# A change to a kernel

A Trainium2 kernel in raw Bass. Each change is traced through the code before it is run; then its result is given, and at the end why.

## The inputs

From the reference program:

~~~python
D_MODEL = 2048
BATCH = 1
SEQ = 128
DEPTH = 1
DEC_BATCH = 1
DEC_SEQ = 512
PAST_LEN = 128
GRID_W = 64
N_MOD = 6
EPS = 1e-6
GLA_HEADS = 4
GLA_DK = D_MODEL // 16
GLA_DV = D_MODEL // 8
GLA_KW = GLA_HEADS * GLA_DK
GLA_VW = GLA_HEADS * GLA_DV
GLA_RANK = 16
GLA_TAU = 16.0
GLA_CHUNK = 64
SWA_HEADS = 16
SWA_KV_HEADS = 4
SWA_GROUP = SWA_HEADS // SWA_KV_HEADS
SWA_HEAD_DIM = 64
SWA_QW = SWA_HEADS * SWA_HEAD_DIM
SWA_KVW = SWA_KV_HEADS * SWA_HEAD_DIM
WINDOW = 128
SWA_BLOCK = 128
ROPE_BASE = 10000.0
N_EXPERTS = 16
EXPERT_FF = D_MODEL // 2
CAPACITY_FACTOR = 2
IN_WIDTHS = (GLA_KW, GLA_KW, GLA_VW, GLA_VW, GLA_RANK, GLA_RANK, SWA_QW, SWA_KVW, SWA_KVW, D_MODEL, D_MODEL)
IN_DIM = 2 * GLA_KW + 2 * GLA_VW + 2 * GLA_RANK + SWA_QW + 2 * SWA_KVW + 2 * D_MODEL
kernel_name = 'hybrid_gla_swa_ec_diffusion_step'
~~~

The reference program's inputs, by name, type and shape:

~~~text
x_prompt: float32 [1, 128, 2048]
x_sample: float32 [1, 512, 2048]
state_gla_fwd: float32 [1, 1, 4, 128, 256]
state_gla_bwd: float32 [1, 1, 4, 128, 256]
cache_k: float32 [1, 1, 128, 4, 64]
cache_v: float32 [1, 1, 128, 4, 64]
c: float32 [1, 2048]
c_ctx: float32 [2048]
w_mod: float32 [1, 2048, 12288]
b_mod: float32 [1, 12288]
g_norm1: float32 [1, 2048]
w_in: float32 [1, 2048, 8736]
w_dec_f: float32 [1, 16, 512]
b_dec_f: float32 [1, 512]
w_dec_b: float32 [1, 16, 512]
b_dec_b: float32 [1, 512]
g_gla: float32 [1, 1024]
attn_sink: float32 [1, 16]
w_branch_a: float32 [1, 1024, 2048]
w_branch_b: float32 [1, 1024, 2048]
w_out: float32 [1, 2048, 2048]
g_norm2: float32 [1, 2048]
w_router: float32 [1, 2048, 16]
w_exp_gate: float32 [1, 16, 2048, 1024]
w_exp_up: float32 [1, 16, 2048, 1024]
w_exp_down: float32 [1, 16, 1024, 2048]
g_final: float32 [2048]
~~~

## The kernel

This version passes the check below. Parts that the changes do not touch are left out, as marked.

~~~python
from contextlib import ExitStack
import numpy as np
import concourse.bass as bass
from concourse import mybir
F32 = mybir.dt.float32
F32R = mybir.dt.float32r
I32 = mybir.dt.int32
U32 = mybir.dt.uint32
ALU = mybir.AluOpType
ACT = mybir.ActivationFunctionType
AX = mybir.AxisListType
ds = bass.ds
P = 128
D = 2048
KT = D // P
LAT, CTX = 512, 128
TOK = LAT + CTX
NT = TOK // P
EPS = 1e-6
BANK = 512
GH, GK, GV, RANK = 4, 128, 256, 16
TAU = 16.0
CH = 64
NCH = TOK // CH
LCH = LAT // CH
SH, SKV, HD = 16, 4, 64
GRP = SH // SKV
NE, FF = 16, 1024
# ... lines 29 to 32 left out
COL_GV = 2 * GH * GK
COL_GR = COL_GV + GH * GV
COL_GA = COL_GR + GH * GV
COL_SQ = COL_GA + 2 * RANK
COL_SKV = COL_SQ + SH * HD
COL_GATE_A = COL_SKV + 2 * SKV * HD
COL_GATE_B = COL_GATE_A + D
GA_TILES = 3
SLOTS = 4
# ... lines 42 to 50 stand in the diff
def mod_place(m):
# ... lines 52 to 57 left out
ESLOTS = 8
# ... lines 59 to 62 left out
SP = 4
AHEAD = 3
P_A = 0
P_GATE = P_A + 9 * KT
P_OUT = P_GATE + 4 * 48
MOD_ROWS = [[r for r in range(48) if 3 + 24 * (r // 24) + r % 24 * 21 // 24 == k] for k in range(48)]
# ... lines 69 to 77 stand in the diff
    c = np.zeros((P, C_END), np.float32)
    i = np.arange(P)
    c[:, C_ID:C_ID + P] = np.eye(P)
# ... lines 81 to 84 left out
    before = np.where(i[None, :] >= i[:, None], 0.0, -1e30)
    after = np.where(i[None, :] <= i[:, None], 0.0, -1e30)
# ... lines 87 to 89 left out
    npair = HD // 4
    inv = (np.float32(10000.0) ** (-np.arange(npair, dtype=np.float32) / np.float32(npair))).astype(np.float32)
    tok = np.arange(LAT)
    d = i % HD
# ... lines 94 to 107 stand in the diff
TILE_AT = ({4: 0, 0: 1, 1: 2, 2: 3, 3: 4}, {4: 0, 3: 1, 2: 2, 1: 3, 0: 4})
class Chain:
    def __init__(self, eng, sem):
        self.eng, self.sem, self.base, self.n = eng, sem, 0, 0
    def step(self, ins):
        ins.then_inc(self.sem, 1)
        self.n += 1
        self.eng.wait_ge(self.sem, self.base + self.n)
# ... lines 116 to 123 left out
def build(nc, T):
    w_mod = T["w_mod"][0].rearrange("(k p) n -> p k n", p=P)
    w_in = T["w_in"][0].rearrange("(k p) n -> p k n", p=P)
# ... lines 127 to 136 left out
    mod_dram = nc.dram_tensor("mod_rows", [2, 6 * D], F32, kind="Internal").ap()
# ... lines 138 to 140 left out
    def row_bcast(row, n=P):
        return row.partition_broadcast(n)
    with ExitStack() as ctx:
        def sb(name, shape, dt=F32):
            return ctx.enter_context(nc.sbuf_tensor(name, shape, dt))
        def sem(name):
            return ctx.enter_context(nc.semaphore(name))
        ps = ctx.enter_context(nc.psum_tensor("ps", [P, 8, BANK], F32))
        cst = sb("cst", [P, C_END])
        ring = sb("ring", [P, SLOTS, SLOT])
        hT = sb("hT", [P, KT, TOK])
        ar_at = nc.sbuf_base
        ar = sb("ar", [P, 30288])
        modc = sb("modc", [P, BANK])
        cond32 = sb("cond32", [P, KT, 32])
# ... lines 156 to 160 left out
        aff = sb("aff", [P, 1, NT + 1, 16])
# ... lines 162 to 166 left out
        part = decay
        ident = cst[:, C_ID:C_ID + P]
        def area(at, *dims):
            n = int(np.prod(dims))
            v = ar[:, at:at + n]
            if len(dims) == 2:
                v = v.rearrange("p (a b) -> p a b", a=dims[0])
            if len(dims) == 3:
                v = v.rearrange("p (a b c) -> p a b c", a=dims[0], b=dims[1])
            return v
# ... lines 177 to 199 left out
        tg, tc = area(27264 + TOK * 2, TOK), area(27264 + TOK * 3, TOK)
# ... lines 201 to 206 stand in the diff
        swT = area(5120, 8, TOK)
        skT = area(10240, SKV, TOK + P)
        svr = area(13312, NT + 1, SKV * HD)
# ... lines 210 to 214 left out
        rp = area(27264, 2, BANK)
# ... lines 216 to 261 left out
        slot_ready = [sem(f"slot_ready{s}") for s in range(SLOTS)]
        slot_used = sem("slots_used")
# ... lines 264 to 270 left out
        s_mT_rd, first_high = sem("mod_rows_read"), sem("first_weights_high")
# ... lines 272 to 277 stand in the diff
        pj_pe, pj_ev = sem("projected"), sem("projection_evacuated")
        ga_w, s_wdec, ga_pe, ga_ev = sem("decay_in_loaded"), sem("decay_w_loaded"), sem("ga_product"), sem("ga_ready")
        wdec0 = sem("wdec_cleared")
        z_pe, z_ln, z_rd, g_b, g_e, g_m, gg_ld = (
            sem("z_products"), sem("z_log"), sem("z_read_then_mod_added"), sem("gla_cumsum"), sem("gla_exp"), sem("gla_scaled"),
            sem("gla_gain_loaded"))
        kt_pe, kt_cp, at_pe, at_cp = sem("kst_transposed"), sem("kst_copied"), sem("aT_product"), sem("aT_masked")
# ... lines 285 to 293 stand in the diff
        mt_pe, mt_cp = sem("merged_transposed"), sem("merged_copied")
# ... lines 295 to 315 left out
        def gate_split(sp, n, q, lo, hi):
            first = GATE_PIECES[q][0]
            def mod_sums(k):
                dve = sp.eng
                for r in MOD_ROWS[first + k]:
                    m, kk = r // 4, r % 4
                    part, row, g = m // 4, r % KT, G_GATE + mod_place(m)
                    v = ring[:, g % SLOTS, kk * BANK:(kk + 1) * BANK]
# ... lines 324 to 330 stand in the diff
                            dve.tensor_scalar(acc, v, c, None, ALU.mult).then_inc(z_rd, 1)
                        else:
                            dve.wait_ge(z_rd, n * 96 + (2 * GH + 32 * part + 2 * row + who))
                            dve.scalar_tensor_tensor(acc, v, c, acc, ALU.mult, ALU.add).then_inc(z_rd, 1)
                    if kk == 3:
                        dve.wait_ge(z_rd, n * 96 + (2 * GH + 32 * part + 2 * row + 3))
# ... lines 337 to 342 stand in the diff
            sp.pieces(P_OUT, n * KT, G_OUT, n, hT, lo, min(hi, 12))
            sp.pieces(P_OUT, n * KT, G_OUT, n, mT_last, max(lo, 12), hi)
        units = [(t, g) for pair in (0, 2) for t in range(NT) for g in (pair, pair + 1)]
        def unit_keys(t):
            if t == NT - 1:
                return [(LAT, P)], [NT - 1]
            lo, hi = max(t - 1, 0), min(t + 1, LAT // P - 1)
# ... lines 350 to 375 left out
        def bank_done(eng, done, before, b, last):
            if b < 4:
                eng.wait_ge(done, before * 4 + (b + 1))
            else:
                eng.wait_ge(piece_used, last + (SP + 1))
        class Split:
            def __init__(self, eng, high):
# ... lines 383 to 389 stand in the diff
                            self.eng.wait_ge(slot_ready[g % SLOTS], gturn * 16 + 16 * (g // SLOTS + 1))
                        self.eng.wait_ge(piece_used, turn + (first + k + 1))
                        self.eng.activation(spW[:, s, 0, :], raw, ACT.Copy)
                        self.eng.activation(spX[:, s, 0, :], (src[k] if type(src) is dict else src[:, k, :]), ACT.Copy).then_inc(piece_high, 1)
                    else:
                        self.eng.wait_ge(piece_high, turn + (first + k + 1))
                        a = self.eng.tensor_tensor(spW[:, s, 1, :], raw, spW[:, s, 0, :].bitcast(F32), ALU.subtract)
                        if k % 4 == 3:
                            a.then_inc(slot_used, 1)
                        self.eng.tensor_tensor(spX[:, s, 1, :], (src[k] if type(src) is dict else src[:, k, :]), spX[:, s, 0, :].bitcast(F32),
                                               ALU.subtract).then_inc(piece_ready, 1)
                        if beside:
                            beside(k)
# ... lines 403 to 412 left out
            def first_tokens(self, k):
                s = k % SP
                if self.high:
                    self.eng.activation(spX[:, s, 0, :], hT[:, k, :], ACT.Copy).then_inc(piece_high, 1)
                else:
                    self.eng.wait_ge(piece_high, P_A + k + 1)
# ... lines 419 to 425 stand in the diff
            def load(g, src, dst=None):
                first, turn = g
                s = first % SLOTS
                sync.wait_ge(slot_used, first + turn + 1)
                sync.sem_inc(loads_issued, 1)
                out = ring[:, s, :] if dst is None else dst(ring[:, s, :])
                sync.dma_start(out, src).then_inc(slot_ready[s], 16)
            def k4(v):
# ... lines 434 to 447 stand in the diff
                for m in range(2):
                    for j in range(4):
                        cols = slice(m * D + q * BANK, m * D + (q + 1) * BANK)
                        load((G_MOD + 8 * q + 4 * m + j, 0), w_mod[:, 4 * j:4 * j + 4, cols], k4)
# ... lines 452 to 462 stand in the diff
                    if at < 4:
                        src = w_in[:, 4 * at:4 * at + 4, ds(n * BANK + (COL_GATE_A, COL_GATE_B)[j // 6], BANK)]
# ... lines 465 to 472 left out
            def expert(e, j):
                sync.wait_ge(piece_ready, e * EXP_G + (P_EXP + j + 1 - ESLOTS))
                sync.sem_inc(loads_issued, 1)
                at, out = ds(e, 1), exp_slot[j % ESLOTS]
# ... lines 477 to 499 left out
        def _(pool):
# ... lines 501 to 513 left out
            for dr, (w, b) in enumerate((("w_dec_f", "b_dec_f"), ("w_dec_b", "b_dec_b"))):
                for g in range(GA_TILES):
                    at = 2 * RANK * g + RANK * dr
# ... lines 517 to 522 stand in the diff
            def load_state(s):
# ... lines 524 to 528 left out
            for s in range(2 * GH):
# ... lines 530 to 532 left out
                if s + 4 < 2 * GH:
# ... lines 534 to 544 stand in the diff
            kc = T["cache_k"][0, 0].rearrange("s h d -> s h d")
            skr_c = skr[:, NT, :].rearrange("p (h e d) -> p h e d", h=SKV, e=2)
            for e in range(2):
                pool.dma_start(skr_c[:, :, e, :], kc).then_inc(kv_ld, 16)
            pool.dma_start(svr[:, NT, :], T["cache_v"][0, 0].rearrange("s h d -> s (h d)")).then_inc(kv_ld, 16)
            pool.wait_ge(k_dup, 2 * NT + 1)
# ... lines 551 to 558 stand in the diff
                                   modc[64 * who:64 * who + 64:32, 0:2 * P], accum_op=ALU.add).then_inc(mc_st, 16)
            for n in range(4):
# ... lines 561 to 567 left out
                if n == 3:
                    pool.wait_ge(piece_ready, P_GATE + 3 * 48 + GATE_PIECES[3][0])
                    for i in range(3):
                        pool.dma_start(hT[:, 4 * i:4 * i + 4, :], mT_dram[:, 4 * i:4 * i + 4, :]).then_inc(mT_ld, 16)
                mod_sum(n, 1)
            pool.wait_ge(piece_used, SP + P_OUT)
            for t in range(NT):
                pool.dma_start(x1[:, t, :], x_of[t]).then_inc(xr_ld, 16)
# ... lines 576 to 582 stand in the diff
                g = g2_half[0:2, :]
                pool.dma_start(g, row_bcast(T["g_norm2"][0, cols], 2)).then_inc(ar_ld, 16)
                pool.wait_ge(ar_ld, 16 * (half + 2))
                pool.tensor_scalar(arows[0:2, cols], arows[0:2, cols], 1.0, None, ALU.add).then_inc(ar_f, 1)
# ... lines 587 to 597 left out
            def scale2_chunk(n):
                if n >= 2:
                    pool.wait_ge(x1_sc, NT * (n - 1))
                for who in range(2):
                    at = 4 * D + n * BANK
# ... lines 603 to 643 left out
            pool.wait_ge(xs_tr, 1)
# ... lines 645 to 651 stand in the diff
            pool.dma_start(gfin, row_bcast(T["g_final"])).then_inc(gf_ld, 16)
            def add_rows(e):
                pool.wait_ge(ye_r, e + 2)
                pool.sem_inc(loads_issued, 1)
# ... lines 656 to 701 left out
        def _(pe):
            def slot(first, turn):
                s = first % SLOTS
                pe.wait_ge(slot_ready[s], turn * 16 + 16 * (first // SLOTS + 1))
                return ring[:, s, :]
# ... lines 707 to 711 left out
            def h_transposes(t):
                pe.wait_ge(h_row, t + 1)
                for q in range(4):
                    if t:
                        pe.wait_ge(h_cp, 4 * (t - 1) + q + 1)
                    for k in range(4 * q, 4 * q + 4):
# ... lines 718 to 728 stand in the diff
                nonlocal n_first
# ... lines 730 to 741 left out
            def mod_transposes(section, m):
# ... lines 743 to 745 left out
                mm.then_inc(s_mT, 1)
            first_granules(0, 8)
# ... lines 748 to 761 stand in the diff
                    pe.wait_ge(piece_ready, turn + (first + k + 1))
# ... lines 763 to 817 left out
            for k0 in range(0, KT, GA_TILES):
                for bank, lo, n in ((6, 0, LAT), (7, LAT, CTX)):
                    for k in range(k0, min(k0 + GA_TILES, KT)):
                        at = 2 * RANK * (k - k0)
# ... lines 822 to 824 left out
            def z_products(h):
                if h == 0:
                    pe.wait_ge(ga_ev, 2)
                    pe.wait_ge(s_wdec, 32 * (GA_TILES + 1))
                else:
                    pe.wait_ge(z_rd, 2 * h)
                for dr in range(2):
                    w = wdec[:, dr, h * GK:(h + 1) * GK]
                    pe.matmul(ps[:, 6 + dr, :], w, gaT[:, 0:LAT], start=True, stop=True)
                    mm = pe.matmul(ps[:, 5, dr * CTX:(dr + 1) * CTX], w, gaT[:, LAT:TOK],
                                   start=True, stop=True, skip_group_check=True)
                mm.then_inc(z_pe, 1)
            for i in (2, 3):
# ... lines 838 to 844 stand in the diff
            pe.wait_ge(s_cst, 32)
            def key_transposes(s, part):
                at = TILE_AT[s % 2]
# ... lines 848 to 865 left out
            def state_products(s, lo, hi):
                h, dr = s // 2, s % 2
                for u in range(lo, hi):
                    c = chunk_order(dr)[u]
                    row, t = (c % 2) * CH, c // 2
                    at = TILE_AT[dr][t]
                    bank, half, _, freed = U_PLACE[u]
# ... lines 873 to 881 left out
            def out_tiles(s, tiles):
                h, dr = s // 2, s % 2
                xq = xq4[s % 4]
                for t in tiles:
# ... lines 886 to 894 left out
                    for c in ([2 * t + 1, 2 * t] if dr else [2 * t, 2 * t + 1]):
                        row = (c % 2) * CH
# ... lines 897 to 919 left out
            for s in range(2 * GH):
                tiles = [4, 0, 1, 2, 3] if s % 2 else [4, 3, 2, 1, 0]
                state_products(s, 0, 4)
# ... lines 923 to 929 stand in the diff
# ... lines 930 to 932 left out
                if s:
# ... lines 934 to 940 stand in the diff
                def bank_free(b):
                    pe.wait_ge(pj_ev, NT * i + b + 1)
                def with_gated_rows(k):
                    c, b = i - 5, k - 2
                    if c >= 0 and 0 <= b < NT:
                        pe.wait_ge(gr_o, c * NT + b + 1)
                        pe.wait_ge(gr_cp, c * NT + b + 1 + (b == 0))
# ... lines 948 to 953 stand in the diff
                if g == 0:
                    pe.wait_ge(k_dup, 2 * NT + 1)
# ... lines 956 to 987 stand in the diff
                product_T(P_A + KT * i, 0, bank_free, pj_pe, between)
            pe.wait_ge(pj_ev, NT * 10)
            pe.wait_ge(sq_rp, 4)
            def scores(u):
                t, g = units[u]
                keys, _ = unit_keys(t)
                if u == 2 * NT:
                    pe.wait_ge(sq_rp, 8)
                for j in range(GRP):
# ... lines 997 to 999 left out
                    at = 0
                    for a, n in keys:
                        mm = pe.matmul(ps[:, j, at:at + n], swT[lo:lo + HD, ch, t * P:(t + 1) * P],
                                       skT[lo:lo + HD, g, a:a + n], start=True, stop=True, skip_group_check=True)
# ... lines 1004 to 1009 stand in the diff
# ... lines 1010 to 1032 left out
                    scores(u + 2)
# ... lines 1034 to 1044 stand in the diff
                    values(i)
            pe.wait_ge(pv_cp, len(units))
            def merged_transpose(n, b, sums):
                pe.wait_ge(gt_dve, n * 10 + (2 * NT + b + 1))
                pe.wait_ge(mt_cp, n * NT + (1 if b < 3 else b - 1))
                if b == 2:
                    pe.wait_ge(mc_ev, sums)
                for q in range(4):
                    mm = pe.transpose(ps[:, 5 + b % 3, q * P:(q + 1) * P], mrow[:, b, q * P:(q + 1) * P], ident)
                mm.then_inc(mt_pe, 1)
            def mod_sum(n, part, bank_copied=None):
# ... lines 1056 to 1062 stand in the diff
                                   start=True, stop=True)
                mm.then_inc(s_mT, 1)
            def gate_products(n, before):
                for q, (first, n_k) in enumerate(GATE_PIECES):
# ... lines 1067 to 1074 left out
                    def with_mod_sum(k):
                        if first + k == 6 and before is not None:
                            mod_sum(before, 2)
                        if first + k == 20:
                            mod_sum(n, 0, None if before is None else n * NT + (NT - 1 - NT))
                        if first + k == 37:
                            mod_sum(n, 1)
# ... lines 1082 to 1088 stand in the diff
            def first_out_bank(b):
# ... lines 1090 to 1096 stand in the diff
            pe.wait_ge(mt_cp, 4 * NT + 1)
            with pe.Fori(1, 4) as n:
# ... lines 1099 to 1104 left out
            def x1_transposes(c, t):
                i = NT * c + t
                pe.wait_ge(x1_sc, i + 1)
                bank = X1_BANKS[i % 6]
# ... lines 1109 to 1241 left out
        def _(act):
# ... lines 1243 to 1261 left out
            def mod_rows(section):
                act.wait_ge(slot_used, SLOTS + 8 * section + 4)
                act.activation(modrow[:, 0, :], ps[:, 6, :], ACT.Copy).then_inc(mr_a, 1)
# ... lines 1265 to 1276 stand in the diff
                sp.first_weights(k)
# ... lines 1278 to 1327 left out
            def out_squares(h):
                act.wait_ge(o_ev, 3 * (h + 1))
                for t in range(NT):
                    ch.step(act.activation(gla_junk, og[:, h, t, :], ACT.Square,
                                           accum_out=rs_gla[:, t * GH + h:t * GH + h + 1]))
# ... lines 1333 to 1338 stand in the diff
                        gla_ln(2 * i + k // 14)
                if i == 0:
                    sp.chunk(3, 0, AHEAD)
                else:
                    act.wait_ge(piece_used, SP + P_A + KT * 4)
# ... lines 1344 to 1361 left out
                act.wait_ge(st_out[dr], 16 * GH)
# ... lines 1363 to 1369 stand in the diff
                    b = k - 5
# ... lines 1371 to 1382 left out
            for b in range(NT):
# ... lines 1384 to 1386 left out
                act.activation(kd[:, :, 0, :], kp, ACT.Copy).then_inc(k_dup, 1)
                act.activation(kd[:, :, 1, :], kp, ACT.Copy).then_inc(k_dup, 1)
                if b == NT - 1:
                    act.activation(krow_out, ps[:, b, 0:SKV * HD], ACT.Copy).then_inc(k_dup, 1)
# ... lines 1391 to 1396 stand in the diff
                    act.activation(skT[:, g, 0:LAT], ps[:, 6, :], ACT.Copy).then_inc(k_cp, 1)
                    act.activation(skT[:, g, LAT:TOK + P], ps[:, 7, 0:2 * P], ACT.Copy).then_inc(k_cp, 1)
            for i in range(2):
# ... lines 1400 to 1406 stand in the diff
                bank_done(act, pj_pe, 7 + i, 4, P_A + KT * (7 + i) + KT - 1)
                act.activation(swT[:, 4 * i:4 * i + 4, TA:TOK], ps[:, 4:6, :].rearrange("p b (c t) -> p (b c) t", c=2),
                               ACT.Copy).then_inc(pj_ev, 1)
# ... lines 1410 to 1420 left out
            for u in range(len(units)):
# ... lines 1422 to 1426 left out
                copy_pT(act, u)
# ... lines 1428 to 1433 stand in the diff
                               ps[:, 5 + b % 3, :].rearrange("p (k t) -> p k t", k=4), ACT.Copy).then_inc(mt_cp, 1)
# ... lines 1435 to 1584 left out
        @block.vector
        def _(dve):
# ... lines 1587 to 1592 stand in the diff
            dve.sem_inc(wo_rd, NT)
            dve.sem_inc(gr_cp, 2)
            dve.sem_inc(mt_cp, 1)
            dve.sem_inc(mT_free, 1)
# ... lines 1597 to 1606 left out
            def modulation(section, m):
                if m:
                    dve.wait_ge(slot_used, SLOTS + 8 * section + 8)
                    dve.tensor_copy(modrow[:, 1, :], ps[:, 7, :]).then_inc(mr_d, 1)
                dve.wait_ge(s_mT, 2 * section + m + 1)
                mT = ps[:, 6 + m, :].rearrange("p (b g c) -> p b c g", b=4, g=4)[:, :, 0:2, :]
                at = slice(KT * m + 4 * section, KT * m + 4 * section + 4)
                v = modT[:, at, :]
                dve.tensor_reduce(v, mT, AX.X, ALU.add).then_inc(s_mT_rd, 1)
                dve.wait_ge(s_mT_rd, 2 * section + m + 1)
                ch.step(dve.tensor_tensor(v, v, bgT[:, at].unsqueeze(2).to_broadcast([P, 4, 2]), ALU.add))
                if m:
                    gain = bgT[:, 2 * KT + 4 * section:2 * KT + 4 * section + 4].unsqueeze(2).to_broadcast([P, 4, 2])
                    ch.step(dve.scalar_tensor_tensor(v, v, 1.0, gain, ALU.add, ALU.mult))
# ... lines 1621 to 1626 left out
            for section in range(SECTIONS):
                lo, hi = 4 * section, 4 * section + 4
# ... lines 1629 to 1662 left out
            for i in range(2):
                for k in range(KT):
                    sp.chunk(2 + i, k, k + 1)
                    if i and k == 0:
                        gla_sums(3)
# ... lines 1668 to 1673 stand in the diff
            def gla_scaled(s):
# ... lines 1675 to 1697 left out
            def state_chain(s, lo, hi):
# ... lines 1699 to 1702 left out
                for u in range(lo, hi):
                    c = order[u]
                    bank, half, made, _ = U_PLACE[u]
# ... lines 1706 to 1716 left out
                    before = state_in[dr][h % 2] if u == 2 else st[:, dr, src, :]
# ... lines 1718 to 1758 left out
            for c in range(3):
                for k in range(AHEAD, KT):
                    if c and k - AHEAD < NT:
                        gated_row(c - 1, k - AHEAD)
# ... lines 1763 to 1782 stand in the diff
                sp.chunk(8, k, k + 1)
# ... lines 1784 to 1854 left out
            def scale_x1(n, b):
                cols, who = slice(n * BANK, (n + 1) * BANK), b // 4
                to = x1[:, b, cols] if n < 3 else xa3[:, b, :]
                dve.tensor_tensor(to, x1[:, b, cols], A2c[n % 2][:, who, :], ALU.mult).then_inc(x1_sc, 1)
            for n in range(4):
# ... lines 1860 to 1879 left out
                for b in range(NT):
                    dve.wait_ge(wo_rd, n * NT + (NT + b + 1))
                    xv = x1[:, b, n * BANK:(n + 1) * BANK]
                    dve.tensor_tensor(xv, xv, wtmp[:, b, :], ALU.add).then_inc(wo_ev, 1)
# ... lines 1884 to 1890 stand in the diff
                dve.wait_ge(sq_part, 3 * NT + t + 1)
            dve.tensor_reduce(stat[:, 0:NT], part[:, :, 0:NT].rearrange("p c t -> p t c"), AX.X, ALU.add).then_inc(n2_sq, 1)
# ... lines 1893 to 2067 left out
def kernel(**inputs):
# ... lines 2069 to 2073 left out
    T = {name: nc.dram_tensor(name, a.shape, F32, kind="ExternalInput").ap() for name, a in arrays.items()}
    for name, shape in OUTS:
        T[name] = nc.dram_tensor(name, shape, F32, kind="ExternalOutput").ap()
# ... lines 2077 to 2079 left out
~~~

## The check

Each version is built for the chip and then run in the instruction-level simulator with its race detector on. The run must end, and the outputs must be finite and agree with the reference within bounds. A version can fail by a data race, a semaphore race, a deadlock, NaN or inf, wrong values, a read of memory that it has not written, or a refusal by the build. The simulator fills memory that was never written with NaN and refuses most reads of bytes that still belong to an earlier tile.

## Change 1, to the kernel above

~~~diff
--- before.py
+++ after.py
@@ -42,9 +42,18 @@
 SLOT = 2048
 G_MOD = 0
 G_A = G_MOD + 2 * KT
-G_M2 = G_A + 3 * 4
-G_A2 = G_M2 + 4 * 4
-G_GATE = G_A2 + 5 * 4
+CHUNK_LOADS = {1: "WMWMWMWM", 2: "WWWW", 3: "WWWW", 4: "WWMWWM", 5: "WWWMW", 6: "WWWMW", 7: "WMWMWMWM", 8: "WMWMWMWM"}
+CHUNK_ORDER = [(kind, i) for i, kinds in CHUNK_LOADS.items() for kind in kinds]
+W_PLACE = [at for at, (kind, i) in enumerate(CHUNK_ORDER) if kind == "W"]
+M_PLACE = [at for at, (kind, i) in enumerate(CHUNK_ORDER) if kind == "M"]
+GATE1_AT = ([(1, min(r + 1, 15)) for r in range(16)]
+            + [(4, k) for k in (6, 7, 8, 9, 12, 13, 14, 15)] + [(5, k) for k in (11, 12, 13, 14)] + [(6, k) for k in (8, 9, 10, 11)]
+            + [(i, min(r + 1, 15)) for i in (7, 8) for r in range(16)])
+G_GATE = G_A + len(CHUNK_ORDER)
+def chunk_granule(i, j):
+    return G_A + W_PLACE[4 * (i - 1) + j]
+def gate1_granule(m):
+    return G_A + M_PLACE[m]
 G_OUT = G_GATE + 4 * 24
 def gate_place(j):
     return 2 * j
@@ -69,9 +78,8 @@
 GATE_PIECES = ((0, KT), (KT, 8), (KT + 8, KT), (2 * KT + 8, 8))
 P_EXP = P_OUT + 4 * KT
 P_END = P_EXP + NE * EXP_G
-C_ID, C_MF, C_MB, C_RST, C_SW, C_SW3, C_COS, C_SIN, C_PERM = np.cumsum(
+C_ID, C_MF, C_MB, C_RST, C_SW, C_SW3, C_COS, C_SIN, C_FLIP = np.cumsum(
     [0, 128, 128, 128, 640, 512, 384, 512, 512]).tolist()
-C_FLIP = C_PERM + 128
 C_FROM = C_FLIP + CAP_L
 C_END = C_FROM + 1
 def constants():
@@ -94,14 +102,9 @@
     pos = np.where((d < HD // 2)[:, None], (tok // 64)[None, :], (tok % 64)[None, :]).astype(np.float32)
     ang = pos * inv[d % npair][:, None]
     c[:, C_COS:C_COS + LAT] = np.cos(ang)
-    c[:, C_SIN:C_SIN + LAT] = np.sin(ang)
+    c[:, C_SIN:C_SIN + LAT] = np.where((i % (2 * npair) < npair)[:, None], -np.sin(ang), np.sin(ang))
     c[0:CAP_L, C_FLIP:C_FLIP + CAP_L] = np.eye(CAP_L)[::-1]
     c[:, C_FROM] = i // 16 * 256
-    for m in range(P):
-        if m % (2 * npair) < npair:
-            c[m + npair, C_PERM + m] = -1.0
-        else:
-            c[m - npair, C_PERM + m] = 1.0
     return c
 U_PLACE = [(5, 0, 3, 0), (6, 0, 4, 0), (5, 1, 3, 0), (6, 1, 4, 0), (5, 0, 7, 3), (6, 0, 8, 4), (5, 1, 7, 3),
            (6, 1, 8, 4), (5, 0, 9, 7)]
@@ -201,6 +204,8 @@
         aTm = area(27264, 2, TOK)
         glag = area(28544, GH * GV)
         gla_junk = area(16000, GV)
+        gate1_acc = [area(at, 2, BANK) for at in (14080, 27264, 29264, 16896)]
+        gate1_ones = aff[:, 0, 0:2, :].rearrange("p a b -> p (a b)")
         state_in = [[st[:, dr, 0, :], area((15360, 16256)[dr], GV)] for dr in range(2)]
         oT = area(0, 8, TOK)
         sil, onr = area(5120, NT, BANK), area(5120 + NT * BANK, NT, BANK)
@@ -272,6 +277,7 @@
         mr_a, mr_d, s_mT, mb_ld, rows_ld, h_m = (
             sem("mod_rows_by_act"), sem("mod_rows_by_dve"),
             sem("mod_rows_transposed_then_summed"), sem("mod_bias"), sem("rows_loaded"), sem("h_modulated"))
+        m1_add = sem("gate1_rows_added")
         mc_ev, mc_st = sem("mod_part_evacuated"), sem("mod_part_added")
         x_ld, h_sq, h_row, h_tr, h_cp = ([sem(f"x_then_first_weights_loaded{t}") for t in range(NT)], sem("x_squared"), sem("h_rows"),
                                          sem("h_transposed"), sem("h_copied"))
@@ -285,9 +291,9 @@
         u_pe, s_up, o_pe, o_ev = sem("U_product"), sem("state_updated"), sem("o_product"), sem("o_evacuated")
         st_out, o_sq = [sem(f"final_state{dr}_stored") for dr in range(2)], sem("o_squared")
         gr_o, gr_tr, gr_cp = sem("gr_gated"), sem("gr_transposed"), sem("gr_copied")
-        sq_pm, sq_rp, kv_ld = sem("rope_permuted"), sem("roped"), sem("cache_loaded")
-        k_dup, k_tr, k_cp, k_pm, k_rp, kv_st = (sem("k_doubled"), sem("k_transposed"), sem("k_copied"),
-                                                sem("k_permuted"), sem("k_roped"), sem("cache_stored"))
+        sq_rp, kv_ld = sem("roped"), sem("cache_loaded")
+        k_dup, k_tr, k_cp, k_rp, kv_st = (sem("k_doubled"), sem("k_transposed"), sem("k_copied"),
+                                          sem("k_roped"), sem("cache_stored"))
         sc_pe, sc_mx, sc_e, sc_n = sem("scores"), sem("scores_masked_and_max"), sem("probs_exp"), sem("probs")
         pt_pe, pt_cp, pv_pe, pv_cp = sem("p_transposed"), sem("pT_copied"), sem("pv_product"), sem("pv_copied")
         gt_pe, gt_act, gt_dve = sem("gate_products"), sem("gate_sigmoid"), sem("gate_merged")
@@ -324,7 +330,7 @@
                     if kk == 0:
                         dve.wait_ge(slot_ready[g % SLOTS], n * 96 + 16 * (g // SLOTS + 1))
                     if row == 0:
-                        dve.wait_ge(s_mT, n * 3 + (part + 6))
+                        dve.wait_ge(s_mT, n * 3 + (part + 10))
                     for who in range(2):
                         acc, c = mod_acc[2 * part + who], cond32[:, row, who:who + 1]
                         if row == 0:
@@ -337,6 +343,25 @@
                         dve.sem_inc(slot_used, 1)
             sp.pieces(P_GATE + first, n * 48, lambda k: G_GATE + gate_place((first + k) // 4), n * 6,
                       (hT, oT, hT, swT)[q], lo, hi, mod_sums)
+        def gate1_rows(dve, i, k):
+            for at, place in enumerate(GATE1_AT):
+                if place != (i, k):
+                    continue
+                block, row = at // KT, at % KT
+                g = gate1_granule(at // 4)
+                v = ring[:, g % SLOTS, row % 4 * BANK:(row % 4 + 1) * BANK]
+                if row % 4 == 0:
+                    dve.wait_ge(slot_ready[g % SLOTS], 16 * (g // SLOTS + 1))
+                for who in range(2):
+                    acc, c = gate1_acc[block][:, who, :], cond32[:, row, who:who + 1]
+                    if row == 0:
+                        dve.tensor_scalar(acc, v, c, None, ALU.mult).then_inc(m1_add, 1)
+                    else:
+                        dve.wait_ge(m1_add, 2 * at + who)
+                        dve.scalar_tensor_tensor(acc, v, c, acc, ALU.mult, ALU.add).then_inc(m1_add, 1)
+                if row % 4 == 3:
+                    dve.wait_ge(m1_add, 2 * at + 3)
+                    dve.sem_inc(slot_used, 1)
         def out_pieces(sp, eng, n, lo, hi):
             if lo == 0:
                 eng.wait_ge(mT_ld, 16 * 3)
@@ -383,7 +408,7 @@
                 self.eng, self.high = eng, high
             def pieces(self, first, turn, granule, gturn, src, lo, hi, beside=None):
                 for k in range(lo, hi):
-                    s, g = (first + k) % SP, granule(k) if beside else granule + k // 4
+                    s, g = (first + k) % SP, granule(k) if callable(granule) else granule + k // 4
                     raw = ring[:, g % SLOTS, :].rearrange("p (k n) -> p k n", k=4)[:, k % 4, :]
                     if self.high:
                         if k % 4 == 0:
@@ -419,7 +444,7 @@
                     self.eng.tensor_tensor(spX[:, s, 1, :], hT[:, k, :], spX[:, s, 0, :].bitcast(F32), ALU.subtract)\
                         .then_inc(piece_ready, 1)
             def chunk(self, i, lo=0, hi=KT):
-                self.pieces(P_A + KT * i, 0, G_A + 4 * (i - 1) if i < 4 else G_A2 + 4 * (i - 4), 0, hT, lo, hi)
+                self.pieces(P_A + KT * i, 0, lambda k: chunk_granule(i, k // 4), 0, hT, lo, hi, lambda k: gate1_rows(self.eng, i, k))
         block = ctx.enter_context(nc.Block())
         @block.sync
         def _(sync):
@@ -434,14 +459,6 @@
                 return v.rearrange("p (k n) -> p k n", k=4)
             def k2(v):
                 return v.rearrange("p (k n) -> p k n", k=2)
-            def modulation(first, count, part):
-                with sync.Fori(0, count) as c:
-                    for j in range(KT):
-                        load((first + j, c * KT), w_mod[:, j, ds(c * D + part * D, D)])
-            def projection(first, count, col):
-                with sync.Fori(0, count) as c:
-                    for j in range(4):
-                        load((first + j, c * 4), w_in[:, 4 * j:4 * j + 4, ds(c * BANK + col, BANK)], k4)
             for t in range(NT):
                 sync.dma_start(xrow[:, t, :], x_of[t]).then_inc(x_ld[t], 16)
             for q in range(SECTIONS):
@@ -452,11 +469,15 @@
                     if m == 0:
                         sync.wait_ge(h_sq, q + 1)
                         sync.dma_start(k4(first_w[:, q, :]), w_in[:, 4 * q:4 * q + 4, 0:BANK]).then_inc(x_ld[q], 16)
-            projection(G_A, 3, BANK)
-            modulation(G_M2, 1, 2)
-            projection(G_A2, 2, COL_GR)
-            projection(G_A2 + 8, 1, COL_SKV)
-            projection(G_A2 + 12, 2, COL_SQ)
+            loaded = {"W": 0, "M": 0}
+            for at, (kind, i) in enumerate(CHUNK_ORDER):
+                block, j = loaded[kind] // 4, loaded[kind] % 4
+                loaded[kind] += 1
+                col = (0, BANK, 2 * BANK, 3 * BANK, COL_GR, COL_GR + BANK, COL_SKV, COL_SQ, COL_SQ + BANK)[i]
+                if kind == "W":
+                    load((G_A + at, 0), w_in[:, 4 * j:4 * j + 4, col:col + BANK], k4)
+                else:
+                    load((G_A + at, 0), w_mod[:, 4 * j:4 * j + 4, 2 * D + block * BANK:2 * D + (block + 1) * BANK], k4)
             with sync.Fori(0, 4) as n:
                 for j in range(12):
                     w, at = (w_a, w_b)[j // 6], j % 6
@@ -517,6 +538,12 @@
                     pool.dma_start(wdec[at:at + RANK, dr, :], T[w][0]).then_inc(s_wdec, 16)
                 at = 2 * RANK * GA_TILES
                 pool.dma_start(wdec[at:at + 1, dr, :], T[b]).then_inc(s_wdec, 16)
+            def gate1_sum(i):
+                pool.wait_ge(mc_ev, i + 1)
+                for who in range(2):
+                    pool.dma_start(mod_dram[who, 2 * D + i * BANK:2 * D + (i + 1) * BANK].rearrange("(h n) -> h n", h=2),
+                                   modc[64 * who:64 * who + 64:32, 0:2 * P], accum_op=ALU.add).then_inc(mc_st, 16)
+            gate1_sum(0)
             pool.wait_ge(g_b, 2 * GH)
             pool.dma_start(glag, row_bcast(T["g_gla"][0])).then_inc(gg_ld, 16)
             pool.wait_ge(piece_used, SP + 4 * KT)
@@ -534,11 +561,6 @@
                     pool.wait_ge(s_up, 9 * s + 9)
                     pool.wait_ge(o_pe, 3 * (s + 1))
                     load_state(s + 4)
-            pool.wait_ge(mc_ev, 1)
-            for g in range(4):
-                col = 2 * D + g * BANK
-                pool.dma_start(mod_dram[:, col:col + BANK], modc[32 * g:32 * g + 2, :],
-                               accum_op=ALU.add).then_inc(mc_st, 16)
             for dr in range(2):
                 pool.wait_ge(st_out[dr], 16 * GH)
             pool.wait_ge(gr_tr, 10)
@@ -551,8 +573,10 @@
             pool.wait_ge(pj_ev, NT * 8)
             pool.dma_start(T["nk"][0, 0].rearrange("s h d -> s (h d)"), krow_out).then_inc(kv_st, 16)
             pool.dma_start(T["nv"][0, 0].rearrange("s h d -> s (h d)"), svr[:, NT - 1, :]).then_inc(kv_st, 16)
+            for i in range(1, 4):
+                gate1_sum(i)
             def mod_sum(n, part):
-                pool.wait_ge(mc_ev, 3 * n + part + 2)
+                pool.wait_ge(mc_ev, 3 * n + part + 5)
                 at = 5 * D + n * BANK if part == 2 else 3 * D + (2 * n + part) * BANK
                 for who in range(2):
                     pool.dma_start(mod_dram[who, at:at + BANK].rearrange("(h n) -> h n", h=2),
@@ -576,7 +600,7 @@
             pool.wait_ge(gt_dve, 9 * NT)
             for who in range(2):
                 mod_load(gt1[:, who, :], who, 2, wo_ld)
-            pool.wait_ge(mc_st, 64 + 32 * 11)
+            pool.wait_ge(mc_st, 128 + 32 * 11)
             pool.dma_start(arows[0:2, :], mod_dram[:, 4 * D:5 * D]).then_inc(ar_ld, 16)
             for half in range(4):
                 cols = slice(half * BANK, (half + 1) * BANK)
@@ -645,7 +669,7 @@
             gather(idxT[0:CAP, 1:2])
             pool.wait_ge(gi_cp, 2)
             gather_rows()
-            pool.wait_ge(mc_st, 64 + 32 * 12)
+            pool.wait_ge(mc_st, 128 + 32 * 12)
             mod_load(gt2[0:CAP_L, :], 0, 5, g2_ld, CAP_L)
             mod_load(gt2[CAP_L:CAP, :], 1, 5, g2_ld, CAP_C)
             pool.wait_ge(slot_used, SLOTS + G_OUT + 16)
@@ -718,11 +742,6 @@
                         mm = pe.transpose(ps[:, q, (k % 4) * P:(k % 4 + 1) * P],
                                           xrow[:, t, k * P:(k + 1) * P], ident)
                     mm.then_inc(h_tr, 1)
-            def mod_product(bank, w, k):
-                for g in range(4):
-                    mm = pe.matmul(ps[32 * g:32 * g + 32, bank, :], cond32[:, k, :], w[:, g * BANK:(g + 1) * BANK],
-                                   start=(k == 0), stop=(k == KT - 1))
-                mm.then_inc(slot_used, 1)
             pe.wait_ge(s_condS, 1)
             n_first = 0
             def first_granules(section, upto):
@@ -748,14 +767,15 @@
             mod_transposes(0, 0)
             mod_transposes(0, 1)
             first_granules(1, 1)
-            n_mod = 0
-            def mod_granules(count):
-                nonlocal n_mod
-                for _ in range(count):
-                    k = n_mod
-                    w = slot(G_M2 + k, 0)
-                    mod_product(7, w, k)
-                    n_mod += 1
+            def gate1_sum(i, bank, lo):
+                pe.wait_ge(m1_add, 2 * KT * (i + 1) + 1)
+                if i:
+                    pe.wait_ge(mc_ev, i)
+                for q in range(4):
+                    mm = pe.matmul(ps[32 * q:32 * q + 32, bank, lo:lo + 2 * P], gate1_ones,
+                                   gate1_acc[i][:, q // 2, q % 2 * 2 * P:(q % 2 + 1) * 2 * P],
+                                   start=True, stop=True, skip_group_check=True)
+                mm.then_inc(s_mT, 1)
             def product(first, turn, n_k, bank_free, done, between=None):
                 for k in range(n_k):
                     s = (first + k) % SP
@@ -838,7 +858,12 @@
                 def bank_free(b):
                     pe.wait_ge(pj_ev, NT * i + b + 1)
                 def with_decays(k):
-                    if k in (1, 8):
+                    if i == 2 and k == 0:
+                        gate1_sum(0, 5, 0)
+                    if i == 2 and k == 2:
+                        pe.wait_ge(mc_ev, 1)
+                        z_products(0)
+                    if k == 8 or i == 3 and k == 1:
                         z_products(2 * (i - 2) + k // 8)
                 product(P_A + KT * i, 0, KT, bank_free, pj_pe, with_decays)
             pe.wait_ge(pj_ev, NT * 5)
@@ -923,7 +948,6 @@
                 if s + 1 < 2 * GH:
                     key_transposes(s + 1, 0)
                     intra_products(s + 1, 0)
-                mod_granules(1)
                 state_products(s, 4, 8)
                 if s + 1 < 2 * GH:
                     key_transposes(s + 1, 1)
@@ -934,7 +958,6 @@
                     out_tiles(s - 1, tiles[1:])
                 if s + 1 < 2 * GH:
                     intra_products(s + 1, 1)
-                mod_granules(1)
             out_tiles(2 * GH - 1, [4, 3, 2, 1, 0])
             pe.wait_ge(o_ev, GH * 3)
             for i in (4, 5, 6):
@@ -948,6 +971,8 @@
                         for q in range(4):
                             mm = pe.transpose(ps[:, 5 + b % 2, q * P:(q + 1) * P], onr[:, b, q * P:(q + 1) * P], ident)
                         mm.then_inc(gr_tr, 1)
+                    if i == 6 and k == 13:
+                        gate1_sum(1, 7, 0)
                 product(P_A + KT * i, 0, KT, bank_free, pj_pe, with_gated_rows)
             pe.wait_ge(gr_cp, 2 + 2 * NT)
             def k_transposes(g):
@@ -956,32 +981,17 @@
                     pe.wait_ge(kv_ld, 48)
                 else:
                     pe.wait_ge(k_cp, 2 * g)
-                    pe.wait_ge(k_rp, g)
                 for t in range(NT + 1):
                     mm = pe.transpose(ps[:, 6 + t // 4, (t % 4) * P:(t % 4 + 1) * P],
                                       skr[:, t, g * 2 * HD:(g + 1) * 2 * HD], ident)
                 mm.then_inc(k_tr, 1)
-            def k_permuted(g):
-                pe.wait_ge(k_cp, 2 * g + 2)
-                pe.matmul(ps[:, 6, :], cst[:, C_PERM:C_PERM + P], skT[:, g, 0:LAT],
-                          start=True, stop=True).then_inc(k_pm, 1)
-            def q_permuted(i):
-                if i < 2:
-                    pe.wait_ge(k_rp, SKV)
-                elif i < 4:
-                    pe.wait_ge(sq_rp, i - 1)
-                else:
-                    pe.wait_ge(sq_rp, i)
-                pe.matmul(ps[:, 6 + i % 2 if i < 4 else 7, :], cst[:, C_PERM:C_PERM + P], swT[:, i, 0:LAT],
-                          start=True, stop=True).then_inc(sq_pm, 1)
             def with_keys(k):
                 if k >= 2 and (k - 2) % 3 == 0 and (k - 2) // 3 < SKV:
                     k_transposes((k - 2) // 3)
-                if k >= 3 and (k - 3) % 3 == 0 and (k - 3) // 3 < SKV:
-                    k_permuted((k - 3) // 3)
             def with_queries(k):
-                if k in (3, 5, 7, 9):
-                    q_permuted((k - 3) // 2)
+                if k == 1:
+                    pe.wait_ge(k_cp, 2 * SKV)
+                    gate1_sum(2, 7, 0)
             for i, between in ((7, with_keys), (8, with_queries)):
                 def bank_free(b):
                     pe.wait_ge(pj_ev, NT * i + b + 1)
@@ -1004,6 +1014,7 @@
                         at += n
                     mm.then_inc(sc_pe, 1)
             scores(0)
+            gate1_sum(3, 7, 0)
             scores(1)
             for u, (t, g) in enumerate(units):
                 _, blocks = unit_keys(t)
@@ -1034,11 +1045,6 @@
                 p_transposes(0)
                 if len(blocks) > 1:
                     p_transposes(1)
-                if u < 4:
-                    q_permuted(4 + u)
-                else:
-                    if u == 4:
-                        pe.wait_ge(sq_rp, 8)
                 for i in range(len(blocks)):
                     if i + 2 < len(blocks):
                         p_transposes(i + 2)
@@ -1056,7 +1062,7 @@
                 pe.wait_ge(z_rd, n * 96 + (2 * GH + 1 + 32 * (part + 1)))
                 if bank_copied is not None:
                     pe.wait_ge(mt_cp, bank_copied)
-                pe.wait_ge(mc_ev, n * 3 + (1 + part))
+                pe.wait_ge(mc_ev, n * 3 + (4 + part))
                 for i in range(4):
                     cols = slice(i % 2 * 2 * P, (i % 2 + 1) * 2 * P)
                     mm = pe.matmul(ps[32 * i:32 * i + 32, 7, 0:2 * P], mod_ones, mod_acc[2 * part + i // 2][:, cols],
@@ -1082,7 +1088,7 @@
                     product(P_GATE + first, n * 48, n_k, bank_free, gt_pe, with_mod_sum)
                     if q == 0 and before is not None:
                         for b in range(NT):
-                            merged_transpose(before, b, n * 3 + 1)
+                            merged_transpose(before, b, n * 3 + 4)
             gate_products(0, None)
             with pe.Fori(1, 4) as n:
                 gate_products(n, n - 1)
@@ -1090,7 +1096,7 @@
                 pe.wait_ge(dve2_step, 3 * NT + b + 1)
             def with_merged(k):
                 if 1 <= k <= NT:
-                    merged_transpose(3, k - 1, 12)
+                    merged_transpose(3, k - 1, 15)
                 if k == NT + 2:
                     mod_sum(3, 2, 4 * NT - 1)
             product(P_OUT, 0, KT, first_out_bank, wo_pe, with_merged)
@@ -1265,12 +1271,14 @@
             mod_rows(0)
             gaw = ar[:, 27264:27264 + KT * 2 * RANK].rearrange("p (k n) -> p k n", k=KT)
             act.dma_start(gaw, w_in[:, :, COL_GA:COL_SQ]).then_inc(ga_w, 16)
-            def mod_part():
-                act.wait_ge(slot_used, SLOTS + G_M2 + KT)
-                act.activation(modc[:, :], ps[:, 7, :], ACT.Copy).then_inc(mc_ev, 1)
+            def gate1_copy(i, bank, lo):
+                act.wait_ge(s_mT, 9 + i)
+                if i:
+                    act.wait_ge(mc_st, 32 * i)
+                act.activation(modc[:, 0:2 * P], ps[:, bank, lo:lo + 2 * P], ACT.Copy).then_inc(mc_ev, 1)
             def mod_sum(n, part):
-                act.wait_ge(s_mT, n * 3 + (9 + part))
-                act.wait_ge(mc_st, n * 96 + (64 + 32 * part))
+                act.wait_ge(s_mT, n * 3 + (13 + part))
+                act.wait_ge(mc_st, n * 96 + (128 + 32 * part))
                 act.activation(modc[:, 0:2 * P], ps[:, 7, 0:2 * P], ACT.Copy).then_inc(mc_ev, 1)
             sp = Split(act, True)
             for k in range(KT):
@@ -1333,6 +1341,8 @@
             for i in range(2):
                 for k in range(AHEAD, KT):
                     sp.chunk(2 + i, k, k + 1)
+                    if i == 0 and k == AHEAD:
+                        gate1_copy(0, 5, 0)
                     if k in (5, 12):
                         gla_abs_exp(2 * i + k // 12)
                     if k in (7, 14):
@@ -1363,7 +1373,6 @@
             sp.chunk(4, 0, AHEAD)
             out_squares(GH - 1)
             act.activation(rs_gla[:, :], rs_gla[:, :], ACT.Sqrt, scale=1.0 / GV, bias=epsb[:, :]).then_inc(o_sq, 1)
-            mod_part()
             for c in range(3):
                 for k in range(AHEAD, KT):
                     sp.chunk(4 + c, k, k + 1)
@@ -1391,6 +1400,8 @@
                 act.activation(svr[:, b, :], ps[:, b, SKV * HD:2 * SKV * HD], ACT.Copy).then_inc(pj_ev, 1)
             for k in range(AHEAD, KT):
                 sp.chunk(7, k, k + 1)
+                if k == AHEAD:
+                    gate1_copy(1, 7, 0)
                 if k >= 6 and k % 3 == 0:
                     g = (k - 6) // 3
                     act.wait_ge(k_tr, g + 1)
@@ -1400,7 +1411,9 @@
                 if i == 0:
                     sp.chunk(8, 0, AHEAD)
                 else:
-                    sp.chunk(8, AHEAD)
+                    sp.chunk(8, AHEAD, 9)
+                    gate1_copy(2, 7, 0)
+                    sp.chunk(8, 9)
                 for b in range(4):
                     bank_done(act, pj_pe, 7 + i, b, P_A + KT * (7 + i) + KT - 1)
                     act.activation(swT[:, 4 * i + b, 0:TA], ps[:, b, 0:TA], ACT.Copy).then_inc(pj_ev, 1)
@@ -1428,6 +1441,8 @@
                 if u + 2 < len(units):
                     softmax_exps(u + 2)
                 copy_o(act, u)
+                if u == 1:
+                    gate1_copy(3, 7, 0)
             def merged_copy(n, b):
                 act.wait_ge(mt_pe, n * NT + (b + 1))
                 act.activation(mTc[:, :, b * P:(b + 1) * P],
@@ -1587,6 +1602,7 @@
             ch = Chain(dve, dve_step)
             dve.memset(cond32[:, :, :], 0.0).then_inc(s_cond0, 1)
             dve.memset(aff[:, 0, NT, :], -1.0)
+            dve.memset(gate1_ones, 1.0).then_inc(m1_add, 1)
             dve.memset(epsb[:, :], EPS).then_inc(s_eps, 1)
             dve.sem_inc(pj_ev, NT)
             dve.sem_inc(gt_dve, NT)
@@ -1668,6 +1684,8 @@
                     if k in (8, 9):
                         gla_sums(4 * i + k - 8)
                     if k == KT - 1:
+                        if i:
+                            dve.wait_ge(s_mT, 9)
                         gla_sums(4 * i + 2)
             gla_sums(2 * GH - 1)
             ch.step(dve.memset(aTm, 0.0))
@@ -1763,20 +1781,22 @@
                     sp.chunk(4 + c, k, k + 1)
                 if c < 2:
                     sp.chunk(5 + c, 0, AHEAD)
-            def rope(v, free, made, bank, done):
+            def rope(v, free, done):
                 dve.wait_ge(*free)
+                dve.stream_shuffle(rp[:, 1, :], v, [(i + HD // 4) % (HD // 2) for i in range(HD // 2)])
                 ch.step(dve.tensor_tensor(rp[:, 0, :], v, cst[:, C_COS:C_COS + LAT], ALU.mult))
-                dve.wait_ge(*made)
-                ch.step(dve.tensor_tensor(rp[:, 1, :], ps[:, bank, :], cst[:, C_SIN:C_SIN + LAT], ALU.mult))
+                ch.step(dve.tensor_tensor(rp[:, 1, :], rp[:, 1, :], cst[:, C_SIN:C_SIN + LAT], ALU.mult))
                 dve.tensor_tensor(v, rp[:, 0, :], rp[:, 1, :], ALU.add).then_inc(done, 1)
             def rope_k(g):
                 dve.wait_ge(k_cp, 2 * g + 2)
-                rope(skT[:, g, 0:LAT], (k_rp, g) if g else (k_cp, 1), (k_pm, g + 1), 6, k_rp)
+                rope(skT[:, g, 0:LAT], (k_rp, g) if g else (k_cp, 1), k_rp)
             def rope_q(i):
                 dve.wait_ge(pj_ev, NT * (9 + i // 4))
-                rope(swT[:, i, 0:LAT], (sq_rp, i) if i else (k_rp, SKV), (sq_pm, i + 1), 6 + i % 2 if i < 4 else 7, sq_rp)
+                rope(swT[:, i, 0:LAT], (sq_rp, i) if i else (k_rp, SKV), sq_rp)
             for k in range(KT):
                 sp.chunk(7, k, k + 1)
+                if k == 7:
+                    dve.wait_ge(s_mT, 10)
                 if k in (7, 10, 13):
                     rope_k((k - 7) // 3)
             for k in range(KT):
@@ -1884,7 +1904,7 @@
                     if n == 3:
                         dve.wait_ge(wo_ev, n * NT + b + 1)
                         scale_x1(n, b)
-            dve.wait_ge(mc_st, 64 + 32 * 12)
+            dve.wait_ge(mc_st, 128 + 32 * 12)
             for t in range(NT):
                 v = x1[:, t, 3 * BANK:]
                 dve.tensor_tensor_reduce(modc[:, :], v, v, 1.0, 0.0, ALU.mult, ALU.add, part[:, 3, PLACE[t]:PLACE[t] + 1]).then_inc(sq_part, 1)
~~~

### Trace

1. Hunks in order.
- Granule map: `CHUNK_LOADS`, `GATE1_AT`, `chunk_granule` and `gate1_granule` interleave W (w_in) and M (w_mod) loads in the ring.
- Constants: C_PERM is dropped and the sign moves into C_SIN.
- New areas `gate1_acc` (14080, 27264, 29264, 16896) and `gate1_ones` in aff.
- Semaphores: `m1_add` is new; `sq_pm` and `k_pm` are removed.
- `gate1_rows` on DVE is called from `chunk` as `beside`, and the `s_mT` constant goes +6 to +10.
- sync: one flat loop of 48 loads.
- Pool: `gate1_sum(0)` early, 1..3 after the cache stores; mc_ev and mc_st constants shift.
- PE: `mod_product` and `mod_granules` are removed; `gate1_sum` runs in bank 5, then in bank 7 three times; permutation matmuls and the `k_rp` wait are removed.
- ACT: `gate1_copy` at four places replaces `mod_part`.
- DVE: memset of ones, waits on `s_mT` 9 and 10, rope by `stream_shuffle`.

2. Granule count. The strings have 8+4+4+6+5+5+8+8 = 48 entries; the old layout had 12+16+20 = 48. W entries number 32 and M entries 4+2+1+1+4+4 = 16. G_GATE does not move, so the later slot turns stay valid.

3. Does DVE free slots in granule order? The loader's `sync.wait_ge(slot_used, first + turn + 1)` is a count, so order matters.
- Chunk 1: W0 at k=3, M0 (row 3) at k=4, W1 at 7, M1 at 8, W2 at 11, M2 at 12, W3 at 15, then rows 14 and 15 both at k=15 and M3.
- Chunk 4 (WWMWWM): W0 3, W1 7, M4 9, W2 11, W3 15, M5 15 after W3.
- Chunk 5: W2 at 11, M6 at 14, W3 at 15.
- Chunk 6: W2 at 11 by the subtract, then M7 at 11 in `beside`, W3 at 15.
All agree with the load order.

4. `m1_add` counts. The ones memset gives 1. Before row `at`, the total is 1+2*at. The wait `2 * at + who` is exactly the count of the same acc's previous write. The slot release waits 2*at+3, both writes of that row. `gate1_sum(i)` waits 32(i+1)+1 = 33, 65, 97, 129: everything in the block. The memset is included, so `gate1_ones` is written before PE reads it. Its shape [P, 32] fills 32 output partitions, and the moving operand has 256 columns.

5. Downstream constants. `s_mT` reaches 8 from four sections, then 9 to 12 from the gate1 sums, so `mod_sum(0,0)` makes 13, as ACT waits. The acc reuse wait is 12+3(n-1)+part+1 = 3n+part+10. `mc_ev` starts the gate part at 4, so Pool's first wait is 5, and `merged_transpose` needs 4+3(n-1)+3 = 3n+4, and 4+9+2 = 15 at the end. `mc_st` is 4*32 = 128. All agree.

6. Does acc[1] (27264 to 28288) overwrite `aTm` while PE reads it? Its first write is at chunk 4, k=6. DVE has passed `piece_high` for k=6, which ACT raised after `piece_used` ≥ first+7; with the bias SP=4 that means piece k=2 of chunk 4 was used. That PE product follows `out_tiles(2 * GH - 1, ...)`, so the reads of `aTm` are over. `rp` shares the same bytes: DVE waits `s_mT` 10 at k=7 of chunk 7 before `rope_k(0)`, after PE's read of acc[1].

7. Rope. The index list is (i+16)%32 over 32 partitions. For m%32<16 the old row gave -v[m+16]; now v[m+16] meets -sin. For the other half v[m-16] meets +sin. The shuffle has no increment, but the next cos product does and is waited on; one intervening DVE op removes the stale read, as the Trainium skill's page "VectorE: DVE Perf Modes" states. The previous rope's final read of `rp` is covered by `free`. The Chain still counts two steps.

8. Bank 5 in chunk 2. `gate1_sum(0, 5, 0)` runs at k=0, ACT copies after its k=3 piece, and `z_products(0)`, which writes bank 5, first does `pe.wait_ge(mc_ev, 1)`. ACT's k=3 piece needs only chunk 1's last piece used, so PE waiting at k=2 does not block it. Closed, both order and progress.

9. Bank 7 in chunk 6 and chunk 7. PE writes `ps[:, 7, 0:256]` with `gate1_sum(1, 7, 0)` at i=6, k=13. ACT reads those columns in `gate1_copy(1, 7, 0)`, placed after `sp.chunk(7, k, k + 1)` with k=AHEAD=3. Next PE writer of bank 7: `with_keys(2)` calls `k_transposes(0)`, whose t=4 and t=5 go to `ps[:, 6 + t // 4, ...]`, that is bank 7 columns 0 to 255. What orders that write after the ACT read? For g=0 the waits are `pe.wait_ge(k_dup, 2 * NT + 1)` and `pe.wait_ge(kv_ld, 48)`.
- `k_dup` reaches 11 in ACT's `for b in range(NT)` loop, which comes before the chunk 7 loop and so before `gate1_copy(1)`.
- `kv_ld` is raised by Pool's cache loads, issued before Pool's `gate1_sum(1)`; they wait on `st_out` and `gr_tr`, not on `mc_ev` 2.
- Chunk 7 `bank_free` needs `pj_ev` up to evacuations by that same loop over b, again before the copy.
- `piece_ready` for k=2 needs only pieces 0 to 2, all issued by ACT ahead of this loop (AHEAD=3). Even piece 3's `piece_high` precedes the copy in ACT's queue.

10. Is an indirect order possible? The `mc_ev` wait of 2 first occurs on PE in `gate1_sum(2)`, chunk 8. The `s_mT` 10 wait is on DVE at k=7, and concerns the sum rather than the copy. `k_cp` is waited on only for g ≥ 1. The body of `product_T` is left out, but `between` at k=2 cannot depend on `mc_ev` through any printed argument. ACT can also be held in the copy by `act.wait_ge(mc_st, 32 * i)`, while PE goes on. So a PE write and an ACT read of the same bytes in one bank are unordered; the Trainium skill's "PSUM" page makes this a collision when simultaneous, and if PE goes first the copy takes key data into the modulation row.

11. Remaining places. `gate1_sum(2)` waits `k_cp` 8 before bank 7 is rewritten, and `mc_ev` 2. `gate1_sum(3)` waits `mc_ev` 3; the later bank 7 `mod_sum(0, 0)` waits `mc_ev` 4. `modc` is protected by `mc_st`. No cycle appears: Pool reaches `gate1_sum(1)` after `pj_ev` NT*8, which ACT supplies before the chunk 8 copy that needs `mc_st` 64.

12. Weighing: counts, slots, rope and area reuse close. The one open place is bank 7 between `gate1_copy(1)` and `k_transposes(0)`, with no wait by PE on the copy. Wrong gate values are possible on some schedules, but the unordered pair exists on all of them, so the detector is expected to report a data race first.

Verdict before the run: it fails with a data race (chance of passing: 10 in 100).

### Result

The version failed with a data race.

~~~text
PsumBankConflict: PSUM bank conflict (core 0): PE WRITE(ps) and the earlier Activation READ(ps) both use PSUM bank 7, partitions 0-31, and nothing orders them: the earlier instruction is Activation instruction #421 and engine PE is only synchronized with Activation instructions through #418.
Prior Instruction I-9898 : ACT Activation wait:S[mod_part_added]>=32 out=[dt.float32@modc_set:[[512, 128], [1, 256]]] in=[dt.float32@ps_set+3584:[[4096, 128], [1, 256]], 0, 1, 0] func=ActivationFunctionType.Copy  update:S[mod_part_evacuated]++1
Current Instruction I-4261 :  PE Matmult out=[dt.float32@ps_set+3584:[[4096, 128], [1, 128]]] in=[dt.float32@cst_set:[[3009, 128], [1, 128]], dt.float32@ar_set+16896:[[30288, 128], [1, 128]]] start_tensor_calc=True stop_tensor_calc=True is_transpose=True tile_size=(128, 128) tile_position=(0, 0) 
~~~

## Trying a fix

Steps 9 and 10 found this: PE's "WRITE(ps)" is the transpose of `skr` by `k_transposes(0)` into bank 7 (offset 3584), and Activation #421 is `gate1_copy(1, 7, 0)`, waiting for `mod_part_added` 32. PE knows Activation only through #418. It needs a wait on the copy's increment, `mc_ev` 2.

~~~diff
--- before.py
+++ after.py
@@ -978,4 +978,5 @@
             def k_transposes(g):
                 if g == 0:
+                    pe.wait_ge(mc_ev, 2)
                     pe.wait_ge(k_dup, 2 * NT + 1)
                     pe.wait_ge(kv_ld, 48)
~~~

`gate1_copy(1, 7, 0)` raises `mc_ev` to 2 and every later copy follows a later PE sum, so the wait orders the read before `k_transposes(0)`. The new risk is a deadlock at k=2 of chunk 7, but ACT's piece 3 needs only chunk 6 used, `s_mT` 10 is already raised by PE, and Pool supplies `mc_st` 32 from its early `gate1_sum(0)`. A second fault hidden in later attention or gate code remains the main doubt. Chance of passing: 82 in 100.

The patched version passed the check.

The run confirms that one wait on the copy's own increment orders the pair and brings no deadlock; the patched version was not run on a chip. It cures the fault and keeps the whole change. PE may now stand at k=2 of chunk 7 until ACT has copied, and the `mc_ev` 2 wait in `gate1_sum(2, 7, 0)` now adds nothing.

## Why change 1 failed

The rule is that two engines on one PSUM bank and 32-partition quadrant need an order; the Trainium skill's PSUM page agrees. Before the change, `mod_part()` read bank 7 ahead of ACT's `k_dup` copies, so PE's `k_dup` wait covered the read. An overlap on a chip raises `PSUM_COLLISION` and spoils the read, and a PE write that comes first replaces the modulation sums with key data.

The trace in hindsight. Steps 9 and 10 decided it and hold: step 9 names the pair of the message, and step 10 finds that PE's first wait for `mc_ev` 2 lies in chunk 8.

The claim that ACT issues pieces 0 to 2 of chunk 7 ahead of the loop rests on left-out lines, supported by the printed loop starting at AHEAD. Step 10 says itself that the body of `product_T` is left out; the message confirms that nothing there orders the pair. The patched version, differing by one wait, passed, so under the simulator no second fault showed in the slot order, the counts, the rope or the area reuse.

To carry over. When a PSUM evacuation moves later in an engine's queue, check that the next access by another engine to that bank and quadrant is ordered, by one wait or a chain of waits, after an increment on the evacuation itself, on a later compute instruction of its engine or on a drain behind it; a wait that covered the old place may now be met before the read.
